# A change to a kernel

A Trainium2 kernel in Tile for eight cores. Each change is traced through the code before it is run; then its result is given, and at the end why.

## The inputs

From the reference program:

~~~python
D_MODEL = 2048
BATCH = 1
SEQ = 256
DEPTH = 1
CHUNK = 64
N_MEM = 256
MIX_WIDTH = D_MODEL
CONV_CH = MIX_WIDTH // 2
CONV_WIDTH = 31
SGU_CH = MIX_WIDTH - CONV_CH
SGU_GROUPS = 8
SGU_GROUP_DIM = SGU_CH // SGU_GROUPS
GMLP_CHUNK = 128
XA_HEADS = 4
XA_HEAD_DIM = D_MODEL // XA_HEADS
D_FF = 5632
MACARON_SCALE = 0.5
RMS_EPS = 1e-6
LN_EPS = 1e-5
kernel_name = "hybrid_conformer_conv_gmlp_macaron"
_drawn_inputs = setup_float32
def setup_float32(seed: int = 0) -> dict:
    key = jax.random.key(0)
    ks = jax.random.split(key, 32)
    L, D, F = DEPTH, D_MODEL, D_FF
    def nrm(k, shape, fan_in):
        return jax.random.normal(k, shape, jnp.float32) * (fan_in ** -0.5)
    def gain(k, shape):
        return 1.0 + 0.05 * jax.random.normal(k, shape, jnp.float32)
    def bias(k, shape, s=0.02):
        return s * jax.random.normal(k, shape, jnp.float32)
    return {
        "x": jax.random.normal(ks[0], (BATCH, SEQ, D), jnp.float32),
        "mem": jax.random.normal(ks[1], (BATCH, N_MEM, D), jnp.float32),
        "ffn1_norm": gain(ks[2], (L, D)),
        "ffn1_w_in": nrm(ks[3], (L, D, 2 * F), D),
        "ffn1_w_out": nrm(ks[4], (L, F, D), F),
        "mix_norm": gain(ks[5], (L, D)),
        "w_mix_in": nrm(ks[6], (L, D, 2 * CONV_CH + 2 * SGU_CH), D),
        "conv_w": nrm(ks[7], (L, CONV_WIDTH, CONV_CH), CONV_WIDTH),
        "conv_b": bias(ks[8], (L, CONV_CH)),
        "conv_ln_g": gain(ks[9], (L, CONV_CH)),
        "conv_ln_b": bias(ks[10], (L, CONV_CH)),
        "sgu_ln_g": gain(ks[11], (L, SGU_CH)),
        "sgu_ln_b": bias(ks[12], (L, SGU_CH)),
        "sgu_w": nrm(ks[13], (L, SGU_GROUPS, GMLP_CHUNK, GMLP_CHUNK), GMLP_CHUNK),
        "sgu_b": 1.0 + 0.1 * jax.random.normal(ks[14], (L, SGU_GROUPS, GMLP_CHUNK), jnp.float32),
        "out_norm_conv": gain(ks[15], (L, CONV_CH)),
        "out_norm_sgu": gain(ks[16], (L, SGU_CH)),
        "w_mix_out": nrm(ks[17], (L, MIX_WIDTH, D), MIX_WIDTH),
        "xattn_norm": gain(ks[18], (L, D)),
        "mem_norm": gain(ks[19], (L, D)),
        "w_q": nrm(ks[20], (L, D, D), D),
        "w_kv": nrm(ks[21], (L, D, 2 * D), D),
        "w_o": nrm(ks[22], (L, D, D), D),
        "ffn2_norm": gain(ks[23], (L, D)),
        "ffn2_w_in": nrm(ks[24], (L, D, 2 * F), D),
        "ffn2_w_out": nrm(ks[25], (L, F, D), F),
        "final_norm": gain(ks[26], (D,)),
    }
def setup_float32(seed=0):
    import zlib
    import numpy as np
    out = dict(_drawn_inputs(seed))
    spreads = {}
    factors = {'conv_b': 2.772,
     'conv_ln_b': 5.714,
     'sgu_ln_g': 3.541,
     'sgu_ln_b': 8.0,
     'xattn_norm': 8.0,
     'mem_norm': 8.0,
     'ffn2_norm': 3.941}
    for name, (base, spread) in spreads.items():
        noise = np.random.default_rng([zlib.crc32(name.encode()), seed]).standard_normal(out[name].shape)
        drawn = base * np.exp(spread * noise) if base else spread * noise
        out[name] = __import__('jax').numpy.asarray(drawn.astype(out[name].dtype))
    for name, factor in factors.items():
        out[name] = (out[name] * factor).astype(out[name].dtype)
    return out
def setup_inputs():
    return {k: jnp.asarray(v).astype(jnp.bfloat16) for k, v in setup_float32(0).items()}
~~~

## The kernel

This version passes the check below.

~~~python
from contextlib import ExitStack, contextmanager
import concourse.bass as bass
import concourse.tile as tile
from concourse import mybir
from concourse.masks import make_identity
BF = mybir.dt.bfloat16
H = mybir.dt.float16
F32 = mybir.dt.float32
I32 = mybir.dt.int32
ALU = mybir.AluOpType
ACTF = mybir.ActivationFunctionType
AX = mybir.AxisListType
GROUPS = [list(range(8))]
ALL8 = ("core_a", "core_b", "hbm")
D = 2048
KT = 16
FPC = 704
RMS_EPS = 1e-6
LN_EPS = 1e-5
def input_shard_spec():
    v = (None, ALL8)
    return {
        "ffn1_w_out": (None, ALL8, None),
        "ffn2_w_out": (None, ALL8, None),
        "mix_norm": v,
        "xattn_norm": v,
        "ffn2_norm": v,
        "final_norm": (ALL8,),
        "conv_w": (None, None, ALL8),
        "conv_b": v,
        "conv_ln_g": v,
        "conv_ln_b": v,
        "sgu_ln_g": v,
        "sgu_ln_b": v,
        "sgu_w": (None, ALL8, None, None),
        "sgu_b": (None, ALL8, None),
        "out_norm_conv": v,
        "out_norm_sgu": v,
        "w_mix_out": (None, None, ALL8),
        "w_q": (None, None, ("core_a", "core_b")),
        "w_o": (None, None, ALL8),
    }
BEHIND = {
    "rs1_0": 4.6,
    "e2_0": 0,
    "rs1_1": 4.4,
    "e2_1": 3,
    "e3_0": 4,
    "e4_0": 4,
    "ek": 3,
    "ev": 1.5,
    "e3_1": 3,
    "e5_0": 3,
    "e4_1": 3,
    "e6_0": 3,
    "e5_1": 3,
    "e7_0": 9,
    "e6_1": 3,
    "e7_1": 40,
}
class Plan:
    def __init__(self, dma):
        self.t, self.dma, self.on = 0.0, dma, False
        self.arr = {}
    def load(self, nm, dur, start):
        self.dma = max(self.dma, start) + dur
        self.arr[nm] = self.dma + 1.8
    def send(self, nm, dur, delta):
        self.dma = max(self.dma, self.t + delta) + dur
        self.arr[nm] = self.dma + 0.9
    def run(self, threads):
        live = []
        for prio, g in threads:
            lat, pe, tmin = next(g)
            live.append([max(lat, tmin), prio, pe, g])
        self.on = True
        while live:
            now = [x for x in live if x[0] <= self.t + 0.05]
            if not now:
                self.t = min(x[0] for x in live)
                continue
            x = min(now, key=lambda z: (0 if z[2] < 0.25 else z[1], z[0]))
            try:
                start = self.t
                lat, pe, tmin, *prio = next(x[3])
                print("STEP %.1f prio %d pe %.1f" % (start,x[1],x[2])); self.t = start + x[2]
                x[0], x[2] = max(self.t + lat, tmin), pe
                if prio:
                    x[1] = prio[0]
            except StopIteration:
                print("STEP %.1f prio %d pe %.1f" % (start,x[1],x[2])); self.t = start + x[2]
                live.remove(x)
def kernel(tc, ins, outs):
    nc = tc.nc
    V, A, G, T, S = nc.vector, nc.scalar, nc.gpsimd, nc.tensor, nc.sync
    ET = mybir.EngineType
    pid_s = S.partition_id()
    pid_v = V.partition_id()
    with ExitStack() as es:
        es.enter_context(nc.allow_non_contiguous_dma(reason="small vectors"))
        const = es.enter_context(tc.tile_pool(name="const", bufs=1))
        wpool = es.enter_context(tc.tile_pool(name="wpool", bufs=1))
        act = es.enter_context(tc.tile_pool(name="act", bufs=1))
        work = es.enter_context(tc.tile_pool(name="work", bufs=2))
        psA = es.enter_context(tc.tile_pool(name="psA", bufs=5, space=bass.MemoryType.PSUM))
        psB = es.enter_context(tc.tile_pool(name="psB", bufs=3, space=bass.MemoryType.PSUM))
        M = Plan(6.3)
        loads = []
        depth = [3]
        queue = []
        gate = [None]
        def after(i, on, why):
            tc.add_manual_dep(
                i.ins, on.ins.name, mybir.DependencyInfo(mybir.DependencyClass.Sync, mybir.DependencyReason.DATA), reason=why
            )
        def load(out, in_, nm=None):
            i = S.dma_start(out=out, in_=in_)
            if M.on:
                n = 1
                for d in in_.shape:
                    n *= d
                M.load(nm, n * 2 / 330e3 * (2 if in_.shape[-1] < 256 else 1), M.t + 1.5)
            if gate[0] is not None:
                after(i, gate[0], "behind a send")
            elif len(loads) >= depth[0]:
                after(i, loads[-depth[0]], "pace loads")
            loads.append(i); print("LOAD %s %.1f" % (nm, M.dma))
            return i
        vec1 = const.tile([16, 128], BF, name="vec1")
        S.dma_start(out=vec1[:], in_=ins["ffn1_norm"][0, :].rearrange("(k p) -> k p", p=128))
        xn_t = act.tile([128, 2, D], BF, name="xn", tag="natA")
        xn = [xn_t[:, 0, :], xn_t[:, 1, :]]
        load(xn[0], ins["x"][0, 0:128, :])
        idf = const.tile([128, 128], F32, name="idf")
        make_identity(nc, idf[:])
        idb = const.tile([128, 128], BF, name="idb")
        V.tensor_copy(out=idb[:], in_=idf[:])
        idh = const.tile([128, 128], H, name="idh")
        V.tensor_copy(out=idh[:], in_=idf[:])
        onesf = const.tile([128, 128], F32, name="onesf")
        V.memset(onesf[:], 1.0)
        onesb = const.tile([128, 128], BF, name="onesb")
        V.memset(onesb[:], 1.0)
        mhalf = const.tile([128, 2], F32, name="mhalf")
        V.memset(mhalf[:], -0.5)
        vecs = const.tile([64, 128], BF, name="vecs")
        V.memset(vecs[:], 0.0)
        apad = const.tile([128, 30 + 256], H, name="apad")
        V.memset(apad[:, 0:30], 0.0)
        sel = const.tile([128, 64], F32, name="sel")
        V.tensor_copy(out=sel[:], in_=idf[:, bass.ds((pid_v % 2) * 64, 64)])
        dummy = const.tile([128, 1], F32, name="dummy")
        SEG = [(0, 0, 256), (1, 0, 320), (0, 256, 448), (1, 320, 384)]
        OFF = [0, 256, 576, 1024]
        F0 = (0, 128, 320, 448, 576, 256)
        def ffn_loads(pre, w_in, w_out):
            wv = w_in[0].rearrange("(k p) f -> p k f", p=128)
            win, wout, todo = [], [], []
            def one_in(gu, c0, cn, off, kc):
                if len(win) <= kc:
                    win.append(wpool.tile([128, 8, 1408], BF, name=f"{pre}win{kc}", tag=f"win{kc}"))
                load(
                    win[kc][:, :, off : off + cn],
                    wv[:, kc * 8 : kc * 8 + 8, bass.ds(pid_s * FPC + (gu * 5632 + c0), cn)],
                    f"{pre}in{off}",
                )
            def one_out(k):
                kp = 128 if k < 5 else 64
                t = wpool.tile([128, D], BF, name=f"{pre}wout{k}", tag=f"wout{k}")
                if k == 5:
                    G.memset(t[64:128, :], 0.0)
                load(t[:kp, :], w_out[0, F0[k] : F0[k] + kp, :], f"{pre}out{k}")
                wout.append(t)
            for (gu, c0, cn), off in zip(SEG, OFF):
                for kc in range(2):
                    todo.append(lambda gu=gu, c0=c0, cn=cn, off=off, kc=kc: one_in(gu, c0, cn, off, kc))
            for k in range(6):
                todo.append(lambda k=k: one_out(k))
            return win, wout, todo
        win1, wout1, todo = ffn_loads("f1", ins["ffn1_w_in"], ins["ffn1_w_out"])
        todo[0]()
        todo[1]()
        load(xn[1], ins["x"][0, 128:256, :])
        for f in todo[2:]:
            f()
        xs_own = []
        for h in range(2):
            t = const.tile([128, 256], BF, name=f"xso{h}")
            S.dma_start(out=t[:], in_=ins["x"][0, h * 128 : (h + 1) * 128, bass.ds(pid_s * 256, 256)])
            xs_own.append(t)
        wmi = wpool.tile([128, KT, 4, 128], BF, name="wmi")
        wmiv = ins["w_mix_in"][0].rearrange("(k p) f -> p k f", p=128)
        def q_mi(b, c):
            load(wmi[:, c * 8 : c * 8 + 8, b, :], wmiv[:, c * 8 : c * 8 + 8, bass.ds(pid_s * 128 + b * 1024, 128)], f"wmi{b}")
        memn = wpool.tile([128, 2, D], BF, name="memn", tag="wk1")
        for h in range(2):
            load(memn[:, h, :], ins["mem"][0, h * 128 : (h + 1) * 128, :])
        for b in (1, 0):
            for c in range(2):
                q_mi(b, c)
        wkvv = ins["w_kv"][0].rearrange("(k p) f -> p k f", p=128)
        def get(nm, shape, tag, dt=BF):
            if nm not in w:
                w[nm] = wpool.tile(shape, dt, name=nm, tag=tag)
            return w[nm]
        def q_16(nm, tag, v, c):
            load(get(nm, [128, KT, 256], tag)[:, c * 8 : c * 8 + 8, :], v[:, c * 8 : c * 8 + 8, :], nm)
        def q_mo(b):
            v = ins["w_mix_out"][0].rearrange("(k p) f -> p k f", p=128)
            load(get(f"wmo{b}", [128, 8, 256], f"wout{4+b}")[:], v[:, b * 8 : b * 8 + 8, :], "wmo")
        def q_q(c):
            wqv = ins["w_q"][0].rearrange("(k p) f -> p k f", p=128)
            load(get(f"wq{c}", [128, 4, 512], f"wout{c}")[:], wqv[:, c * 4 : c * 4 + 4, :], "wq")
        wov = ins["w_o"][0].rearrange("(k p) f -> p k f", p=128)
        w = {}
        def two(fn, *a):
            for c in range(2):
                queue.append(lambda c=c: fn(*a, c))
        depth[0] = 2
        two(q_16, "wk", "wk0", wkvv[:, :, bass.ds(pid_s * 256, 256)])
        two(q_mi, 3)
        two(q_mi, 2)
        two(q_16, "wv", "wk1", wkvv[:, :, bass.ds(pid_s * 256 + 2048, 256)])
        two(q_mo)
        for c in range(4):
            queue.append(lambda c=c: q_q(c))
        two(q_16, "wo", "wk0", wov)
        vT = const.tile([128, 64], F32, name="vT")
        row = {}
        def gcol(nm, i):
            return vT[:, row[nm] + i : row[nm] + i + 1]
        def rpow(out, ss, scale, eps, n=1):
            p = ss.shape[0]
            V.tensor_scalar(out, ss, scale, eps, ALU.mult, ALU.add)
            G.tensor_tensor(out, out, mhalf[0:p, 0:n], ALU.pow)
        def transpose_q(src, gT, dst, h, q):
            pt = psB.tile([128, 4, 128], BF, name="npt", tag="s")
            for j in range(4):
                T.transpose(pt[:, j, :], src[:, (q * 4 + j) * 128 : (q * 4 + j + 1) * 128], idb[:])
            if q % 2 == 0:
                gb = gT[:, q * 4 : q * 4 + 4].unsqueeze(2).to_broadcast([128, 4, 128])
                V.tensor_tensor(dst[:, q * 4 : q * 4 + 4, h * 128 : (h + 1) * 128], pt[:], gb, ALU.mult)
            else:
                for j in range(4):
                    k = q * 4 + j
                    A.activation(dst[:, k, h * 128 : (h + 1) * 128], pt[:, j, :], ACTF.Copy, scale=gT[:, k : k + 1])
        def transpose_g(src, gT, dst, h):
            for q in range(4):
                transpose_q(src, gT, dst, h, q)
        def row_ss(src, r):
            jk = work.tile([128, D], BF, name="nxs", tag="big")
            ss = work.tile([128, 1], F32, name="nss")
            A.activation(jk[:], src, ACTF.Square, accum_out=ss[:])
            rpow(r, ss[:], 1.0 / D, RMS_EPS)
        ex, sem = {}, {}
        sent = set()
        cur = [None]
        @contextmanager
        def phase(stream, bufs):
            for nm, (shape, tag) in bufs.items():
                ex[nm] = act.tile(shape, H, name=nm, tag=tag)
            with tc.collective(
                replica_groups=GROUPS, shared_outs=[ex[n][:] for n in bufs], sems=len(bufs), stream=stream
            ) as c:
                sem.update(zip(bufs, c.sems))
                cur[0] = c
                yield
        def send(nm, src, last, pattern, delta, n):
            ensure(nm)
            inc = cur[0].remote_dma_broadcast_einops(ex[nm][:].bitcast(I32), src.bitcast(I32), remote_sem=sem[nm], **pattern)
            cur[0].wait_inc(sem[nm], inc, acquire=[ex[nm][:]])
            print("SEND %s t %.1f start %.1f arr" % (nm, M.t, max(M.dma, M.t+delta)), end=" "); M.send(nm, n * 0.00142 * 2, delta)
            print("%.1f" % M.arr[nm]); end = M.dma + BEHIND.get(nm, 0)
            gate[0] = last
            i = 0
            while queue and M.dma < end - 0.8:
                if i == 4:
                    gate[0] = None
                queue.pop(0)()
                i += 1
            gate[0] = None
        def gather(nm, src, last, delta):
            send(nm, src, last, {"repeat": "R p f -> S p R f"}, delta, src.shape[1])
        def a2a(nm, src, last, delta):
            send(nm, src, last, {"rearrange": "R p S f -> S p R f"}, delta, src.shape[2])
        def await_(*nms):
            while any(n not in M.arr for n in nms):
                yield (0.3, 0, 0)
        def in_mm(win, xk, ps, off):
            for k in range(KT):
                T.matmul(ps, win[k // 8][:, k % 8, off : off + 128], xk(k), start=(k == 0), stop=(k == KT - 1))
        def off_g(f):
            return f * 128 if f < 2 else 640 + (f - 2) * 128
        def off_u(f):
            return 256 + f * 128 if f < 2 else 1024 + (f - 2) * 128
        def new_hid():
            hid = work.tile([128, 6, 128], H, name="hid")
            V.memset(hid[64:128, 5, :], 0.0)
            return hid
        def hid_evac(hid, f, gp, up, Rb):
            n = 128 if f < 5 else 64
            g = work.tile([128, 128], F32, name="ff_g", tag="w512", bufs=8)
            V.tensor_tensor(g[:n, :], gp, Rb[:n, :], ALU.mult)
            u = work.tile([128, 128], F32, name="ff_u", tag="w512", bufs=8)
            V.tensor_tensor(u[:n, :], up, Rb[:n, :], ALU.mult)
            th = work.tile([128, 128], F32, name="ff_th", tag="w512", bufs=8)
            A.activation(th[:n, :], g[:n, :], ACTF.Tanh, scale=0.5)
            V.tensor_tensor(u[:n, :], g[:n, :], u[:n, :], ALU.mult)
            V.scalar_tensor_tensor(hid[:n, f, :], th[:n, :], 1.0, u[:n, :], ALU.add, ALU.mult)
        def ffn_tile(win, xk, Rb, hid, f):
            ps = psA.tile([128, 2, 128], F32, name="ffps", tag="a")
            if f < 5:
                in_mm(win, xk, ps[:, 0, :], off_g(f))
                in_mm(win, xk, ps[:, 1, :], off_u(f))
                hid_evac(hid, f, ps[:, 0, :], ps[:, 1, :], Rb)
            else:
                in_mm(win, xk, ps[:, 0, :], 512)
                hid_evac(hid, f, ps[64:128, 0, :], ps[0:64, 0, :], Rb)
        def out_T(wout, hid, send, q):
            ps = psA.tile([128, 4, 128], F32, name="fops", tag="a")
            for c in range(4):
                ct = q * 4 + c
                for k in range(6):
                    T.matmul(ps[:, c, :], wout[k][:, ct * 128 : ct * 128 + 128], hid[:, k, :], start=(k == 0), stop=(k == 5))
            return A.copy(send[:, q * 4 : q * 4 + 4, :], ps[:])
        def out_N(wout, hid, send, q):
            ps = psA.tile([128, 512], F32, name="fops2", tag="a")
            for k in range(6):
                T.matmul(ps[:], hid[:, k, :], wout[k][:, q * 512 : q * 512 + 512], start=(k == 0), stop=(k == 5))
            return A.copy(send[:, q * 512 : q * 512 + 512], ps[:])
        def sum8(nm):
            r = ex[nm]
            t1 = work.tile([128, 4, 256], H, name="s8a", tag="w2k")
            V.tensor_tensor(t1[:], r[:, 0:4, :], r[:, 4:8, :], ALU.add)
            t2 = work.tile([128, 2, 256], H, name="s8b", tag="w1k", bufs=5)
            V.tensor_tensor(t2[:], t1[:, 0:2, :], t1[:, 2:4, :], ALU.add)
            t3 = work.tile([128, 256], F32, name="s8c", tag="w1k", bufs=5)
            V.tensor_tensor(t3[:], t2[:, 0, :], t2[:, 1, :], ALU.add)
            return t3
        def x_pay(x, gname):
            pay = work.tile([128, 258], H, name="xpay", tag="pay", bufs=3)
            sq = work.tile([128, 2, 128], BF, name="xsq", tag="w512", bufs=8)
            A.activation(sq[:], x[:], ACTF.Square)
            for c in range(2):
                V.tensor_scalar(pay[:, c * 128 : c * 128 + 128], x[:, c, :], gcol(gname, c), None, ALU.mult)
            return pay, sq
        def x_send(pay, sq, nm):
            ps = psB.tile([128, 1], F32, name="ssps", tag="s")
            for c in range(2):
                T.matmul(ps[:], sq[:, c, :], onesb[:, 0:1], start=(c == 0), stop=(c == 1))
            last = V.tensor_copy(out=pay[:, 256:258].bitcast(F32), in_=ps[:])
            gather(nm, pay[:], last, 0.9)
        def recv_stat(nm, c0, n):
            st = work.tile([128, n], F32, name=f"rst{n}")
            v = ex[nm][:, :, c0 : c0 + 2 * n].bitcast(F32).rearrange("p r s -> p s r")
            V.tensor_reduce(out=st[:], in_=v, axis=AX.X, op=ALU.add)
            return st
        def bcast_rows(cols, n):
            dg = work.tile([128, 2, 128], F32, name="bdg", tag="w1k", bufs=5)
            for i in range(n):
                V.tensor_scalar(dg[:, i, :], idf[:], cols[:, i : i + 1], None, ALU.mult)
            ps = psB.tile([128, 2, 128], F32, name="bps", tag="s")
            T.matmul(ps[:, 0:n, :], onesf[:], dg[:, 0:n, :], start=True, stop=True)
            return ps
        def recv_x(nm):
            st = recv_stat(nm, 256, 1)
            r = work.tile([128, 1], F32, name="rx")
            rpow(r[:], st[:], 1.0 / D, RMS_EPS)
            e = ex[nm]
            def xk(k):
                return e[:, k // 2, (k % 2) * 128 : (k % 2) * 128 + 128]
            return xk, r
        def rb_of(r):
            ps = bcast_rows(r, 1)
            Rb = work.tile([128, 128], F32, name="Rb")
            A.copy(Rb[:], ps[:, 0, :])
            return Rb
        x1, x2, x3, x3n, Rx, hid1, xres = {}, {}, {}, {}, {}, {}, {}
        xT = act.tile([128, KT, 256], H, name="xT", tag="xT")
        g1T = const.tile([128, 16], F32, name="g1T")
        gch = const.tile([128, 1], F32, name="gch")
        diag = const.tile([128, 31, 128], BF, name="diag")
        swT = const.tile([128, 128], BF, name="swT")
        kown = const.tile([128, 4, 256], H, name="kown")
        Bt = const.tile([128, 8, 256], H, name="Bt")
        def xk1(h):
            return lambda k: xT[:, k, h * 128 : (h + 1) * 128]
        def small_loads():
            r0 = 0
            for nm, src, n in [
                ("mem", ins["mem_norm"][0, :], 16),
                ("mix", ins["mix_norm"][0, :], 2),
                ("xattn", ins["xattn_norm"][0, :], 2),
                ("ffn2", ins["ffn2_norm"][0, :], 2),
                ("gconv", ins["out_norm_conv"][0, :], 1),
                ("gsgu", ins["out_norm_sgu"][0, :], 1),
            ]:
                G.dma_start(out=vecs[r0 : r0 + n, :], in_=src.rearrange("(k p) -> k p", p=128))
                row[nm] = r0
                r0 += n
            G.dma_start(out=vecs[r0 : r0 + 31, :], in_=ins["conv_w"][0, :, :])
            row["convw"] = r0
            def bload(nm, src, n):
                t = const.tile([128, n], BF, name=nm)
                G.dma_start(out=t[:], in_=src.partition_broadcast(128))
                w[nm] = t
            w["sw"] = const.tile([128, 128], BF, name="sw")
            G.dma_start(out=w["sw"][:], in_=ins["sgu_w"][0, 0, :, :])
            for nm, src in [("cb", ins["conv_b"][:, :]), ("sb", ins["sgu_b"][0, :, :])]:
                w[nm] = const.tile([128, 128], BF, name=nm)
                G.memset(w[nm][:], 0.0)
                G.dma_start(out=w[nm][0:1, :], in_=src)
            bload("clg", ins["conv_ln_g"][0, :], 128)
            bload("clb", ins["conv_ln_b"][0, :], 128)
            bload("slg", ins["sgu_ln_g"][0, :], 128)
            bload("slb", ins["sgu_ln_b"][0, :], 128)
            bload("gfin", ins["final_norm"][:], 256)
        def late_consts():
            pv = psB.tile([128, 64], BF, name="pv", tag="s")
            T.transpose(pv[:], vecs[:], idb[0:64, 0:64])
            V.tensor_copy(out=vT[:], in_=pv[:])
            V.tensor_scalar(gch[:], gcol("gconv", 0), 0.5, None, ALU.mult)
            psw = psB.tile([128, 128], BF, name="psw", tag="s")
            T.transpose(psw[:], w["sw"][:], idb[:])
            V.tensor_copy(out=swT[:], in_=psw[:])
            V.memset(swT[64:128, 0:64], 0.0)
        def residuals():
            for h in range(2):
                pt = psB.tile([128, 2, 128], BF, name="xrp", tag="s")
                for c in range(2):
                    T.transpose(pt[:, c, :], xs_own[h][:, c * 128 : (c + 1) * 128], idb[:])
                t = const.tile([128, 2, 128], F32, name=f"xres{h}")
                V.tensor_copy(out=t[:], in_=pt[:])
                xres[h] = t
        def diags(a, b):
            for k in range(a, b):
                V.tensor_scalar(diag[:, k, :], idb[:], gcol("convw", k), 0.5, ALU.mult, ALU.mult)
        def ffn1():
            yield (0, 0.3, 0)
            pv1 = psB.tile([128, 16], BF, name="pv1", tag="s")
            T.transpose(pv1[:], vec1[:], idb[0:16, 0:16])
            V.tensor_copy(out=g1T[:], in_=pv1[:])
            rr = work.tile([128, 2], F32, name="xrr")
            for h in range(2):
                hid1[h] = new_hid()
            ps = {}
            def gates(h, fs):
                for f in fs:
                    ps[h, f] = psA.tile([128, 2, 128], F32, name="ffps", tag="a")
                    in_mm(win1, xk1(h), ps[h, f][:, 0, :], off_g(f))
            def ups(h, fs):
                for f in fs:
                    in_mm(win1, xk1(h), ps[h, f][:, 1, :], off_u(f))
                    hid_evac(hid1[h], f, ps[h, f][:, 0, :], ps[h, f][:, 1, :], Rx[h])
            transpose_g(xn[0], g1T, xT, 0)
            row_ss(xn[0], rr[:, 0:1])
            gates(0, (0, 1))
            transpose_g(xn[1], g1T, xT, 1)
            row_ss(xn[1], rr[:, 1:2])
            small_loads()
            gates(1, (0, 1))
            for h in range(2):
                Rx[h] = rb_of(rr[:, h : h + 1])
            ups(0, (0, 1))
            ups(1, (0, 1))
            gates(0, (2, 3, 4))
            for h in range(2):
                ffn_tile(win1, xk1(h), Rx[h], hid1[h], 5)
            late_consts()
            ups(0, (2, 3, 4))
            for h, f in ((1, 2), (1, 3), (1, 4)):
                ffn_tile(win1, xk1(h), Rx[h], hid1[h], f)
            residuals()
            A.activation(dummy[:], mhalf[:, 0:1], ACTF.Gelu)
            for h in range(2):
                snd = work.tile([128, 16, 128], H, name="rs_send", tag="big")
                for q in range(4):
                    yield (0, 1.6, 0)
                    last = out_T(wout1, hid1[h], snd, q)
                    diags((h * 4 + q) * 4, min(31, (h * 4 + q) * 4 + 4))
                yield (0, 0, 0)
                a2a(f"rs1_{h}", snd[:].rearrange("p (s c) t -> p s (c t)", s=8), last, 1.1)
            w["ffn1"] = True
            yield (0, 0, 0)
        mixst = {}
        def chain(h):
            yield (0, 0, 0)
            while f"rs1_{h}" not in M.arr:
                yield (0.3, 0, 0)
            yield (0, 0, M.arr[f"rs1_{h}"])
            t3 = sum8(f"rs1_{h}")
            x = act.tile([128, 2, 128], F32, name=f"x1_{h}", tag=f"x{h}", bufs=2)
            V.scalar_tensor_tensor(x[:].rearrange("p c t -> p (c t)"), t3[:], 0.25, xres[h][:].rearrange("p c t -> p (c t)"), ALU.mult, ALU.add)
            x1[h] = x
            pay, sq = x_pay(x, "mix")
            yield (2.6, 0.1, 0)
            x_send(pay, sq, f"e2_{h}")
            yield (0, 2.1, M.arr[f"e2_{h}"])
            xk, r = recv_x(f"e2_{h}")
            pg = psA.tile([128, 2, 128], F32, name="mig", tag="a")
            for b in (1, 0):
                for k in range(KT):
                    T.matmul(pg[:, b, :], wmi[:, k, b, :], xk(k), start=(k == 0), stop=(k == KT - 1))
            Rb = rb_of(r)
            t = work.tile([128, 2, 128], F32, name="mi_t", tag="w1k", bufs=5)
            V.tensor_tensor(t[:], pg[:], Rb[:].unsqueeze(1).to_broadcast([128, 2, 128]), ALU.mult)
            th = work.tile([128, 128], F32, name="mi_th", tag="w512", bufs=8)
            A.activation(th[:], t[:, 1, :], ACTF.Tanh, scale=0.5)
            V.scalar_tensor_tensor(apad[:, 30 + h * 128 : 30 + h * 128 + 128], th[:], 1.0, t[:, 0, :], ALU.add, ALU.mult)
            st = work.tile([128, 4], F32, name="mi_st")
            yield (1.5, 2.1, 0)
            pc = psB.tile([128, 128], F32, name="cps", tag="s")
            T.matmul(pc[:], onesb[:], w["cb"][:], start=True, stop=False)
            for k in range(31):
                T.matmul(pc[:], apad[:, h * 128 + k : h * 128 + k + 128], diag[:, k, :], start=False, stop=(k == 30))
            cs = work.tile([128, 128], F32, name="mi_cs")
            A.activation(cs[:], pc[:], ACTF.Identity, accum_out=st[:, 0:1])
            jk2 = work.tile([128, 128], F32, name="mi_jk", tag="w512", bufs=8)
            A.activation(jk2[:], cs[:], ACTF.Square, accum_out=st[:, 1:2])
            yield from await_("wmi3")
            yield (0, 1.05, M.arr["wmi3"])
            pu = psA.tile([128, 2, 128], F32, name="miu", tag="a")
            for k in range(KT):
                T.matmul(pu[:, 0, :], xk(k), wmi[:, k, 3, :], start=(k == 0), stop=(k == KT - 1))
            vs = work.tile([128, 128], F32, name="mi_vs")
            A.activation(vs[:], pu[:, 0, :], ACTF.Gelu, scale=r[:], accum_out=st[:, 2:3])
            jk = work.tile([128, 128], F32, name="mi_jk", tag="w512", bufs=8)
            last = A.activation(jk[:], vs[:], ACTF.Square, accum_out=st[:, 3:4])
            gather(f"e3_{h}", st[:].bitcast(H), last, 2.6)
            yield from await_("wmi2")
            yield (0, 1.05, M.arr["wmi2"])
            for k in range(KT):
                T.matmul(pu[:, 1, :], wmi[:, k, 2, :], xk(k), start=(k == 0), stop=(k == KT - 1))
            us = work.tile([128, 128], F32, name="mi_us")
            V.tensor_tensor(us[:], pu[:, 1, :], Rb[:], ALU.mult)
            A.activation(us[:], us[:], ACTF.Gelu)
            if h == 1:
                A.activation(dummy[:], mhalf[:, 0:1], ACTF.Exp)
            yield (0, 0, M.arr[f"e3_{h}"])
            s4 = recv_stat(f"e3_{h}", 0, 4)
            mv = work.tile([128, 2, 2], F32, name="mm_mv")
            V.tensor_scalar(mv[:].rearrange("p a b -> p (a b)"), s4[:], 1.0 / 1024, None, ALU.mult)
            mu = mv[:, :, 0]
            var = work.tile([128, 2], F32, name="mm_var")
            V.tensor_tensor(var[:], mu, mu, ALU.mult)
            V.tensor_tensor(var[:], mv[:, :, 1], var[:], ALU.subtract)
            rs = work.tile([128, 2], F32, name="mm_rs")
            rpow(rs[:], var[:], 1.0, LN_EPS, 2)
            pay = work.tile([128, 260], H, name="ypay", tag="pay", bufs=3)
            vn = work.tile([128, 128], F32, name="mm_vn", tag="w512", bufs=8)
            V.tensor_scalar(vn[:], vs[:], mv[:, 1, 0:1], rs[:, 1:2], ALU.subtract, ALU.mult)
            V.tensor_tensor(vn[:], vn[:], w["slg"][:], ALU.mult)
            vb = work.tile([128, 128], H, name="mm_vb", tag="w512", bufs=8)
            V.tensor_tensor(vb[:], vn[:], w["slb"][:], ALU.add)
            yield (2.8, 0.2, 0)
            pm = psB.tile([128, 128], F32, name="mmps", tag="s")
            T.matmul(pm[:], onesb[:], w["sb"][:], start=True, stop=False)
            T.matmul(pm[:], vb[:], swT[:], start=False, stop=True)
            yb = work.tile([128, 128], F32, name="mm_yb", tag="w512", bufs=8)
            V.tensor_tensor(yb[:], pm[:], us[:], ALU.mult)
            sq = work.tile([128, 128], BF, name="mm_sq", tag="w512", bufs=8)
            A.activation(sq[:], yb[:], ACTF.Square)
            V.tensor_scalar(pay[:, 128:256], yb[:], gcol("gsgu", 0), None, ALU.mult)
            sst = work.tile([128, 2], F32, name="mm_ss")
            z = work.tile([128, 128], F32, name="mm_z", tag="w512", bufs=8)
            V.tensor_scalar(z[:], cs[:], mv[:, 0, 0:1], rs[:, 0:1], ALU.subtract, ALU.mult)
            V.tensor_tensor(z[:], z[:], w["clg"][:], ALU.mult)
            V.tensor_tensor(z[:], z[:], w["clb"][:], ALU.add)
            th = work.tile([128, 128], F32, name="mm_th", tag="w512", bufs=8)
            A.activation(th[:], z[:], ACTF.Tanh, scale=0.5)
            y2 = work.tile([128, 128], H, name="mm_y2", tag="w512", bufs=8)
            V.scalar_tensor_tensor(y2[:], th[:], 1.0, z[:], ALU.add, ALU.mult)
            jk = work.tile([128, 128], F32, name="mi_jk", tag="w512", bufs=8)
            A.activation(jk[:], y2[:], ACTF.Square, scale=0.5, accum_out=sst[:, 0:1])
            yield (2.2, 0.2, 0)
            pss = psB.tile([128, 1], F32, name="ssps", tag="s")
            T.matmul(pss[:], sq[:], onesb[:, 0:1], start=True, stop=True)
            pt = psB.tile([128, 128], H, name="mmpt", tag="s")
            T.transpose(pt[:], y2[:], idh[:])
            V.tensor_scalar(pay[:, 0:128], pt[:], gch[:], None, ALU.mult)
            V.tensor_copy(out=sst[:, 1:2], in_=pss[:])
            last = V.tensor_copy(out=pay[:, 256:260].bitcast(F32), in_=sst[:])
            gather(f"e4_{h}", pay[:], last, 1.4)
            yield from await_("wmo")
            yield (0, 2.1, max(M.arr[f"e4_{h}"], M.arr["wmo"]))
            e = ex[f"e4_{h}"]
            st = recv_stat(f"e4_{h}", 256, 2)
            r = work.tile([128, 2], F32, name="mo_r")
            rpow(r[:], st[:], 1.0 / 1024, RMS_EPS, 2)
            ps = psA.tile([128, 2, 2, 128], F32, name="mops", tag="a")
            for c in range(2):
                for b in range(2):
                    for R in range(8):
                        T.matmul(ps[:, c, b, :], w[f"wmo{b}"][:, R, c * 128 : c * 128 + 128], e[:, R, b * 128 : b * 128 + 128], start=(R == 0), stop=(R == 7))
            pb = bcast_rows(r, 2)
            Rb = work.tile([128, 2, 128], F32, name="mo_Rb", tag="w1k", bufs=5)
            A.copy(Rb[:], pb[:])
            t = work.tile([128, 2, 2, 128], F32, name="mo_t", tag="w2k")
            for c in range(2):
                V.tensor_tensor(t[:, c, :, :], ps[:, c, :, :], Rb[:], ALU.mult)
            x = act.tile([128, 2, 128], F32, name=f"x2_{h}", tag=f"x{h}", bufs=2)
            V.tensor_tensor(x[:], t[:, :, 0, :], t[:, :, 1, :], ALU.add)
            V.tensor_tensor(x[:], x[:], x1[h][:], ALU.add)
            x2[h] = x
            pay, sq = x_pay(x, "xattn")
            yield (3.6, 0.1, 0)
            x_send(pay, sq, f"e5_{h}")
            yield from await_("wq")
            yield (0.5, 2.2, max(M.arr[f"e5_{h}"] + 0.5, M.arr["wq"]))
            nm = f"e5_{h}"
            e = ex[nm]
            xq = work.tile([128, KT, 64], H, name="xq", tag="w2k")
            src = e[:, :, 0:256].rearrange("p r (j t) -> p r j t", j=2)
            for j in range(2):
                V.tensor_copy(out=xq[:].rearrange("p (r j) t -> p r j t", j=2)[:, :, j, :], in_=src[:, :, j, bass.ds((pid_v % 2) * 64, 64)])
            st = recv_stat(nm, 256, 1)
            psq = psA.tile([128, 4, 64], F32, name="atq", tag="a")
            for dt in range(4):
                for k in range(KT):
                    w["q%d" % h] = True
                    T.matmul(psq[:, dt, :], w[f"wq{k // 4}"][:, k % 4, dt * 128 : dt * 128 + 128], xq[:, k, :], start=(k == 0), stop=(k == KT - 1))
            ps1 = psB.tile([64, 1], F32, name="atp1", tag="s")
            T.matmul(ps1[:], sel[:], st[:], start=True, stop=True)
            qT = work.tile([128, 4, 64], H, name="qT", tag="w512", bufs=8)
            V.tensor_copy(out=qT[:], in_=psq[:])
            r = work.tile([64, 1], F32, name="at_r")
            rpow(r[:], ps1[:], 512.0 / D, 512.0 * RMS_EPS)
            yield from await_("ek")
            yield (0.6, 0.4, M.arr["ek"])
            if "kown" not in w:
                w["kown"] = True
                h2 = (pid_v // 2) * 2
                V.tensor_copy(out=kown[:].rearrange("p (a b) m -> p a (b m)", a=2), in_=ex["ek"][:, bass.ds(h2, 2), :])
            pss = psB.tile([64, 256], F32, name="atps", tag="s")
            for dt in range(4):
                T.matmul(pss[:], qT[:, dt, :], kown[:, dt, :], start=(dt == 0), stop=(dt == 3))
            mx = work.tile([64, 1], F32, name="at_mx")
            V.reduce_max(out=mx[:], in_=pss[:], axis=AX.X)
            nb = work.tile([64, 1], F32, name="at_nb")
            V.tensor_scalar(nb[:], mx[:], r[:], -1.0, ALU.mult, ALU.mult)
            ee = work.tile([64, 256], F32, name="at_e", tag="w1k", bufs=5)
            sm = work.tile([64, 1], F32, name="at_sm")
            A.activation(ee[:], pss[:], ACTF.Exp, bias=nb[:], scale=r[:], accum_out=sm[:])
            rc = work.tile([64, 1], F32, name="at_rc")
            V.reciprocal(out=rc[:], in_=sm[:])
            P = work.tile([64, 256], H, name="at_P", tag="w512", bufs=8)
            V.tensor_scalar(P[:], ee[:], rc[:], None, ALU.mult)
            yield (2.3, 0.2, 0)
            pt = psB.tile([128, 2, 64], H, name="atpt", tag="s")
            for mt in range(2):
                T.transpose(pt[:, mt, :], P[:, mt * 128 : mt * 128 + 128], idh[0:64, 0:64])
            pay = work.tile([128, 128], H, name="ppay", tag="pay", bufs=3)
            last = V.tensor_copy(out=pay[:], in_=pt[:].rearrange("p a b -> p (a b)"))
            gather(f"e6_{h}", pay[:], last, 1.0)
            yield (0, 1.1, M.arr[f"e6_{h}"])
            while not w.get("B"):
                yield (0.5, 1.1, 0)
            e = ex[f"e6_{h}"][:].rearrange("p (hh tq) (mt t) -> p hh tq mt t", tq=2, mt=2)
            ps = psA.tile([128, 2, 128], F32, name="aops", tag="a")
            for c in range(2):
                i = 0
                for hh in range(4):
                    for mt in range(2):
                        T.matmul(ps[:, c, :], Bt[:, hh * 2 + mt, c * 128 : c * 128 + 128], e[:, hh, :, mt, :], start=(i == 0), stop=(i == 7))
                        i += 1
            x = act.tile([128, 2, 128], F32, name=f"x3_{h}", tag=f"x{h}", bufs=2)
            V.tensor_tensor(x[:], ps[:], x2[h][:], ALU.add)
            x3[h] = x
            pay, sq = x_pay(x, "ffn2")
            yield (1.2, 0.2, 0)
            x_send(pay, sq, f"e7_{h}")
            pt = psB.tile([128, 2, 128], F32, name="x3p", tag="s")
            for c in range(2):
                T.transpose(pt[:, c, :], x[:, c, :], idf[:])
            t = act.tile([128, 256], F32, name=f"x3n_{h}")
            A.copy(t[:], pt[:].rearrange("p c t -> p (c t)"))
            x3n[h] = t
            yield (0, 0.1, M.arr[f"e7_{h}"] + 0.3, 5 + h)
            xk, r = recv_x(f"e7_{h}")
            hid = new_hid()
            for f in (0, 1, 5, 2, 3, 4):
                need = f"f2in{256 if f < 2 else 576 if f == 5 else 1024}"
                yield from await_(need)
                yield (0, 2.1 if f < 5 else 1.1, M.arr[need])
                if f == 0:
                    Rb2 = rb_of(r)
                ffn_tile(win2, xk, Rb2, hid, f)
            snd = work.tile([128, D], H, name="rs_send", tag="big")
            for q in range(4):
                yield from await_("f2out5")
                yield (0.2, 1.6, M.arr["f2out5"])
                last = out_N(wout2, hid, snd, q)
            yield (0, 0, 0)
            a2a(f"rs2_{h}", snd[:].rearrange("p (s c) -> p s c", s=8), last, 1.1)
            yield (0, 0, M.arr[f"rs2_{h}"])
            t3 = sum8(f"rs2_{h}")
            x4 = work.tile([128, 256], F32, name="x4", tag="w1k", bufs=5)
            V.scalar_tensor_tensor(x4[:], t3[:], 0.25, x3n[h][:], ALU.mult, ALU.add)
            pay = work.tile([128, 258], H, name="fpay", tag="pay", bufs=3)
            jk = work.tile([128, 256], BF, name="fjk", tag="w512", bufs=8)
            ss = work.tile([128, 1], F32, name="fss")
            A.activation(jk[:], x4[:], ACTF.Square, accum_out=ss[:])
            V.tensor_tensor(pay[:, 0:256], x4[:], w["gfin"][:], ALU.mult)
            last = V.tensor_copy(out=pay[:, 256:258].bitcast(F32), in_=ss[:])
            gather(f"e9_{h}", pay[:], last, 3.0)
            yield (0, 0, M.arr[f"e9_{h}"])
            st = recv_stat(f"e9_{h}", 256, 1)
            r = work.tile([128, 1], F32, name="fr")
            rpow(r[:], st[:], 1.0 / D, RMS_EPS)
            o = work.tile([128, 8, 256], BF, name="fo", tag="big")
            V.tensor_scalar(o[:], ex[f"e9_{h}"][:, :, 0:256], r[:], None, ALU.mult)
            S.dma_start(out=outs[0][0, h * 128 : (h + 1) * 128, :], in_=o[:].rearrange("p r c -> p (r c)"))
        def kv_mm(wk_, ps, dt, c):
            for k in range(c * 8, c * 8 + 8):
                T.matmul(ps[:, dt, :], wk_[:, k, dt * 128 : dt * 128 + 128], w["memT"][:, k, :], start=(k == 0), stop=(k == KT - 1))
        def memory():
            yield (0, 0, 0.3)
            memT = wpool.tile([128, KT, 256], H, name="memT", tag="win1")
            w["memT"] = memT
            rm = work.tile([128, 2], F32, name="mrr")
            sm = work.tile([128, 2, 4], F32, name="msm")
            for q in range(8):
                yield (0, 0, 1.5 + q * 0.8)
                jk = work.tile([128, 512], BF, name="msq", tag="w1k", bufs=5)
                A.activation(jk[:], memn[:, q // 4, (q % 4) * 512 : (q % 4) * 512 + 512], ACTF.Square, accum_out=sm[:, q // 4, q % 4 : q % 4 + 1])
            V.tensor_reduce(out=rm[:], in_=sm[:], axis=AX.X, op=ALU.add)
            rpow(rm[:], rm[:], 1.0 / D, RMS_EPS, 2)
            yield (0, 0, 10)
            for q in range(8):
                yield (0.3, 0.3, 0)
                transpose_q(memn[:, q // 4, :], vT[:, row["mem"] : row["mem"] + 16], memT, q // 4, q % 4)
            for b, nm in ((0, "ek"), (1, "ev")):
                ps = psA.tile([128, 2, 256], F32, name="kvps", tag="a")
                for dt in range(2):
                    for c in range(2):
                        need = "wv" if b else "wk"
                        yield from await_(need)
                        yield (0, 1.05, M.arr[need])
                        kv_mm(w["wk"] if b == 0 else w["wv"], ps, dt, c)
                if b == 0:
                    pb = bcast_rows(rm, 2)
                    Rm = work.tile([128, 256], F32, name="Rm", tag="Rm", bufs=1)
                    A.copy(Rm[:], pb[:].rearrange("p a t -> p (a t)"))
                t = work.tile([128, 2, 256], H, name="kvt")
                last = V.tensor_tensor(t[:], ps[:], Rm[:].unsqueeze(1).to_broadcast([128, 2, 256]), ALU.mult)
                gather(nm, t[:].rearrange("p d m -> p (d m)"), last, 1.3)
            w["ev_sent"] = True
        def make_B():
            yield (0, 0, 0)
            yield from await_("ev", "wo")
            yield (0, 1.0, max(M.arr["ev"], M.arr["wo"]))
            vall = ex["ev"][:].rearrange("p r (d m) -> p r d m", d=2)
            for hh in range(4):
                ps = psA.tile([128, 2, 256], F32, name="Bps", tag="a")
                for mt in range(2):
                    i = 0
                    for R in (2 * hh, 2 * hh + 1):
                        for dt in range(2):
                            T.matmul(ps[:, mt, :], vall[:, R, dt, mt * 128 : mt * 128 + 128], w["wo"][:, R * 2 + dt, :], start=(i == 0), stop=(i == 3))
                            i += 1
                A.copy(Bt[:, hh * 2 : hh * 2 + 2, :], ps[:])
                if hh < 3:
                    yield (0, 1.0, 0)
            w["B"] = True
        SCHED = [
            ("p1", {
                "rs1_0": ([128, 8, 256], "s0"),
                "rs1_1": ([128, 8, 256], "s1"),
                "e2_0": ([128, 8, 258], "s2"),
                "e2_1": ([128, 8, 258], "s3"),
                "e3_0": ([128, 8, 8], "t0"),
                "e3_1": ([128, 8, 8], "t1"),
                "ek": ([128, 8, 512], "natA"),
                "ev": ([128, 8, 512], "xT"),
                "e4_0": ([128, 8, 260], "s4"),
                "e5_0": ([128, 8, 258], "s5"),
            }),
            ("p2", {
                "e4_1": ([128, 8, 260], "s3"),
                "e6_0": ([128, 8, 128], "u0"),
                "e5_1": ([128, 8, 258], "s0"),
                "e7_0": ([128, 8, 258], "s1"),
                "e6_1": ([128, 8, 128], "u1"),
                "e7_1": ([128, 8, 258], "s2"),
            }),
            ("p3", {
                "rs2_0": ([128, 8, 256], "s3"),
                "e9_0": ([128, 8, 258], "s4"),
                "rs2_1": ([128, 8, 256], "s5"),
                "e9_1": ([128, 8, 258], "s0"),
            }),
        ]
        open_ctx = []
        def ensure(nm):
            while nm not in ex:
                if open_ctx:
                    open_ctx.pop().__exit__(None, None, None)
                stream, bufs = SCHED.pop(0)
                c = phase(stream, bufs)
                c.__enter__()
                open_ctx.append(c)
        win2, wout2, todo2 = ffn_loads("f2", ins["ffn2_w_in"], ins["ffn2_w_out"])
        queue += todo2
        with tc.manual_schedule():
            M.run([(3, ffn1()), (0, chain(0)), (2, chain(1)), (1, memory()), (4, make_B())])
            open_ctx.pop().__exit__(None, None, None)
~~~

## The check

Each version is built for the chip and then run in the instruction-level simulator with its race detector on. The run must end, and the outputs must be finite and agree with the reference within bounds. A version can fail by a data race, a semaphore race, a deadlock, NaN or inf, wrong values, a read of memory that it has not written, or a refusal by the build. The simulator fills memory that was never written with NaN and refuses most reads of bytes that still belong to an earlier tile. Tile gives a tile its slot at its first write; tiles of one tag take their slots in the order in which the code first writes them, while other ready work may be reordered; a deadlock over slots is found when the kernel is built.

## Change 1, to the kernel above

~~~diff
--- before.py
+++ after.py
@@ -41,14 +41,14 @@
         "w_o": (None, None, ALL8),
     }
 BEHIND = {
-    "rs1_0": 4.6,
-    "e2_0": 0,
-    "rs1_1": 4.4,
+    "rs1_0": 6,
+    "e2_0": 3,
+    "ek": 1.5,
+    "ev": 1.5,
+    "rs1_1": 3,
+    "e3_0": 3,
     "e2_1": 3,
-    "e3_0": 4,
-    "e4_0": 4,
-    "ek": 3,
-    "ev": 1.5,
+    "e4_0": 3,
     "e3_1": 3,
     "e5_0": 3,
     "e4_1": 3,
@@ -192,12 +192,6 @@
         wmiv = ins["w_mix_in"][0].rearrange("(k p) f -> p k f", p=128)
         def q_mi(b, c):
             load(wmi[:, c * 8 : c * 8 + 8, b, :], wmiv[:, c * 8 : c * 8 + 8, bass.ds(pid_s * 128 + b * 1024, 128)], f"wmi{b}")
-        memn = wpool.tile([128, 2, D], BF, name="memn", tag="wk1")
-        for h in range(2):
-            load(memn[:, h, :], ins["mem"][0, h * 128 : (h + 1) * 128, :])
-        for b in (1, 0):
-            for c in range(2):
-                q_mi(b, c)
         wkvv = ins["w_kv"][0].rearrange("(k p) f -> p k f", p=128)
         def get(nm, shape, tag, dt=BF):
             if nm not in w:
@@ -216,15 +210,21 @@
         def two(fn, *a):
             for c in range(2):
                 queue.append(lambda c=c: fn(*a, c))
+        memn = act.tile([128, 2, D], BF, name="memn", tag="natA")
+        for h in range(2):
+            load(memn[:, h, :], ins["mem"][0, h * 128 : (h + 1) * 128, :])
+        for nm, tag, off in (("wk", "wk0", 0), ("wv", "wk1", 2048)):
+            for c in range(2):
+                q_16(nm, tag, wkvv[:, :, bass.ds(pid_s * 256 + off, 256)], c)
         depth[0] = 2
-        two(q_16, "wk", "wk0", wkvv[:, :, bass.ds(pid_s * 256, 256)])
+        two(q_mi, 1)
+        two(q_mi, 0)
         two(q_mi, 3)
         two(q_mi, 2)
-        two(q_16, "wv", "wk1", wkvv[:, :, bass.ds(pid_s * 256 + 2048, 256)])
         two(q_mo)
+        two(q_16, "wo", "wk0", wov)
         for c in range(4):
             queue.append(lambda c=c: q_q(c))
-        two(q_16, "wo", "wk0", wov)
         vT = const.tile([128, 64], F32, name="vT")
         row = {}
         def gcol(nm, i):
@@ -258,7 +258,7 @@
         @contextmanager
         def phase(stream, bufs):
             for nm, (shape, tag) in bufs.items():
-                ex[nm] = act.tile(shape, H, name=nm, tag=tag)
+                ex[nm] = (wpool if tag.startswith("win") else act).tile(shape, H, name=nm, tag=tag)
             with tc.collective(
                 replica_groups=GROUPS, shared_outs=[ex[n][:] for n in bufs], sems=len(bufs), stream=stream
             ) as c:
@@ -477,10 +477,12 @@
                 for q in range(4):
                     yield (0, 1.6, 0)
                     last = out_T(wout1, hid1[h], snd, q)
-                    diags((h * 4 + q) * 4, min(31, (h * 4 + q) * 4 + 4))
+                    if h == 0:
+                        diags(q * 8, min(31, q * 8 + 8))
                 yield (0, 0, 0)
                 a2a(f"rs1_{h}", snd[:].rearrange("p (s c) t -> p s (c t)", s=8), last, 1.1)
-            w["ffn1"] = True
+                if h == 0:
+                    yield from memory()
             yield (0, 0, 0)
         mixst = {}
         def chain(h):
@@ -713,40 +715,42 @@
         def kv_mm(wk_, ps, dt, c):
             for k in range(c * 8, c * 8 + 8):
                 T.matmul(ps[:, dt, :], wk_[:, k, dt * 128 : dt * 128 + 128], w["memT"][:, k, :], start=(k == 0), stop=(k == KT - 1))
+        def memory_ss():
+            for q in range(8):
+                yield (0, 0, 2.5 + q * 0.8)
+                if q == 0:
+                    w["rm"] = work.tile([128, 2], F32, name="mrr")
+                    sm = work.tile([128, 2, 4], F32, name="msm")
+                jk = work.tile([128, 512], BF, name="msq", tag="w1k", bufs=5)
+                A.activation(jk[:], memn[:, q // 4, (q % 4) * 512 : (q % 4) * 512 + 512], ACTF.Square, accum_out=sm[:, q // 4, q % 4 : q % 4 + 1])
+            V.tensor_reduce(out=w["rm"][:], in_=sm[:], axis=AX.X, op=ALU.add)
+            rpow(w["rm"][:], w["rm"][:], 1.0 / D, RMS_EPS, 2)
         def memory():
-            yield (0, 0, 0.3)
             memT = wpool.tile([128, KT, 256], H, name="memT", tag="win1")
             w["memT"] = memT
-            rm = work.tile([128, 2], F32, name="mrr")
-            sm = work.tile([128, 2, 4], F32, name="msm")
             for q in range(8):
-                yield (0, 0, 1.5 + q * 0.8)
-                jk = work.tile([128, 512], BF, name="msq", tag="w1k", bufs=5)
-                A.activation(jk[:], memn[:, q // 4, (q % 4) * 512 : (q % 4) * 512 + 512], ACTF.Square, accum_out=sm[:, q // 4, q % 4 : q % 4 + 1])
-            V.tensor_reduce(out=rm[:], in_=sm[:], axis=AX.X, op=ALU.add)
-            rpow(rm[:], rm[:], 1.0 / D, RMS_EPS, 2)
-            yield (0, 0, 10)
-            for q in range(8):
-                yield (0.3, 0.3, 0)
+                yield (0.2, 0.3, 0)
                 transpose_q(memn[:, q // 4, :], vT[:, row["mem"] : row["mem"] + 16], memT, q // 4, q % 4)
-            for b, nm in ((0, "ek"), (1, "ev")):
+            yield from kv(0)
+        def kv(b):
+            for b, nm in [((0, "ek"), (1, "ev"))[b]]:
                 ps = psA.tile([128, 2, 256], F32, name="kvps", tag="a")
                 for dt in range(2):
                     for c in range(2):
-                        need = "wv" if b else "wk"
-                        yield from await_(need)
-                        yield (0, 1.05, M.arr[need])
+                        yield (0.3 if b == 0 else 0, 1.05, 0)
                         kv_mm(w["wk"] if b == 0 else w["wv"], ps, dt, c)
                 if b == 0:
-                    pb = bcast_rows(rm, 2)
-                    Rm = work.tile([128, 256], F32, name="Rm", tag="Rm", bufs=1)
+                    pb = bcast_rows(w["rm"], 2)
+                    w["Rm"] = Rm = work.tile([128, 256], F32, name="Rm", tag="Rm", bufs=1)
                     A.copy(Rm[:], pb[:].rearrange("p a t -> p (a t)"))
                 t = work.tile([128, 2, 256], H, name="kvt")
-                last = V.tensor_tensor(t[:], ps[:], Rm[:].unsqueeze(1).to_broadcast([128, 2, 256]), ALU.mult)
+                last = V.tensor_tensor(t[:], ps[:], w["Rm"][:].unsqueeze(1).to_broadcast([128, 2, 256]), ALU.mult)
                 gather(nm, t[:].rearrange("p d m -> p (d m)"), last, 1.3)
-            w["ev_sent"] = True
         def make_B():
             yield (0, 0, 0)
+            yield from await_("rs1_1")
+            yield from kv(1)
+            yield (0, 0, 0, 4)
             yield from await_("ev", "wo")
             yield (0, 1.0, max(M.arr["ev"], M.arr["wo"]))
             vall = ex["ev"][:].rearrange("p r (d m) -> p r d m", d=2)
@@ -770,7 +774,7 @@
                 "e2_1": ([128, 8, 258], "s3"),
                 "e3_0": ([128, 8, 8], "t0"),
                 "e3_1": ([128, 8, 8], "t1"),
-                "ek": ([128, 8, 512], "natA"),
+                "ek": ([128, 8, 512], "win0"),
                 "ev": ([128, 8, 512], "xT"),
                 "e4_0": ([128, 8, 260], "s4"),
                 "e5_0": ([128, 8, 258], "s5"),
@@ -802,5 +806,5 @@
         win2, wout2, todo2 = ffn_loads("f2", ins["ffn2_w_in"], ins["ffn2_w_out"])
         queue += todo2
         with tc.manual_schedule():
-            M.run([(3, ffn1()), (0, chain(0)), (2, chain(1)), (1, memory()), (4, make_B())])
+            M.run([(3, ffn1()), (0, chain(0)), (2, chain(1)), (1, memory_ss()), (1, make_B())])
             open_ctx.pop().__exit__(None, None, None)
~~~

### Trace

1. Hunks in diff order.
 - `BEHIND`: new load budgets per send.
 - `memn`: leaves tag `wk1` for `act` tag `natA` (8 KiB, shared with `xn`). Its loads, and those of `wk` (`wk0`) and `wv` (`wk1`), are issued before the run. `q_mi(1)` and `q_mi(0)` become queued; `wo` moves ahead of `wq`.
 - `phase`: a tag starting with `win` comes from `wpool`.
 - `ffn1`: all diagonals are built in h=0; `memory()` runs between the halves.
 - `memory` splits into `memory_ss`, `memory` and `kv(b)`; `make_B` runs `kv(1)`.
 - `ek`: `natA` becomes `win0`. The thread list changes.

2. Names. `q_16` reaches `get`, which uses `w`. The new calls stand after `w = {}` and `two`, and `wkvv` is already bound. `w["ffn1"]` and `w["ev_sent"]` have no printed reader. `yield (0, 0, 0, 4)` fits `lat, pe, tmin, *prio`, and the first yield of each thread is a triple. In `kv`, the list `[((0, "ek"), (1, "ev"))[b]]` is evaluated before `b` is rebound. All legal.

3. Can `memn` in `natA` deadlock with `xn`? Its load is written before the readers of `xn`, so it waits on SP for their end. Those readers need `vec1`, `idb`, the x loads and, between them on TensorE, `win1`; every one of these is loaded ahead of `memn`. The squares of `memn` run on ScalarE, a strict FIFO in the Trainium skill's PSUM page, so they must be written after the ScalarE readers of `xn`. In `M.run` at t=0 both chains and `make_B` only yield 0.3. Then `ffn1` runs from its first yield to the `yield (0, 1.6, 0)` of `out_T`, which writes both `transpose_g` and both `row_ss`. `memory_ss` has tmin 2.5. So the squares come later and no cycle forms.

4. Who writes `rm` before `bcast_rows(w["rm"], 2)`? `memory_ss` has tmin 2.5, 3.3, ..., 8.1, resumes for the last time near 8.1, and after q=7 reduces `sm` and calls `rpow`. `rs1_0` goes out near 6.7, the eight transposes take until about 10.7, and four `kv_mm` steps to about 16. The read is later than the write.

5. Are `wmi1` and `wmi0` loaded before `mig`, which has no await for them? One load is 128·8·128·2/330e3·2 = 1.59. `rs1_0` has budget 6, so pops occur at offsets 0, 1.59, 3.18 and 4.77, all below 5.2: four pops, exactly b=1 and b=0, both halves. `mig` follows `e2_0`, hence later. Closed.

6. `M.arr` is set by the first half of a pair, so a partial pair could let a reader run before its second load is written. Pops per budget 3: offsets 0 and 1.59 below 2.2, two. Budget 1.5: one. After `rs1_0` and `e2_0` at least 6 items are out, so `wmi3` is complete. `e3_0` makes 8, so `wmi2` is complete. `e4_0` makes 10, so both `wmo` are out. These hold without `ek`.

7. `wo` is items 11 and 12. Before `ev` the count is 4+2+1 = 7 plus twos: 9, 11 or 13. `ev` adds one, giving 10, 12 or 14, and further sends add two. `make_B` awaits `wo` only after its own `ev`, so it never sees item 11 without 12. `wq` is items 13 to 16, needed after `e5_0`. By then `rs1_0` 4, `e2_0` 2, `ek` 1, `rs1_1` 2, `ev` 1, `e3_0` 2, `e2_1` 2, `e4_0` 2, `e3_1` 2 and `e5_0` 2 make 20. `e2_1` follows `rs1_1` by a few units, well ahead of `e5_0`. All four tiles exist.

8. The `f2` pairs. Items 17 to 20 go out in twos (1.59, 1.99). Items 21 to 23 cost 2.78, 2.78 and 2.38, one per budget of 3. `e7_0` has budget 9, limit 8.2. Even starting at item 22 its offsets 0, 2.78, 5.16 and 7.54 pop 22 to 25, past the last input half (24). `f2out5` is awaited by name and is a single load. No unwritten half is reached.

9. `ek` in `win0`. It takes 8 KiB of a slot of 8·1408·2 = 22528 bytes. `phase` is first entered at the send of `rs1_0`, after every `in_mm` of both halves has been written, so old weights have no later reader. The next owner is `f2win0`, whose load may be written before the copy `V.tensor_copy(out=kown[...], in_=ex["ek"]...)`. SP then waits for that copy. Does the copy need a load behind it on SP? It follows `e5_0`, `wq` and `ek`; `wq` is items 13 to 16, ahead of item 17. The engine issuing the remote sends is not printed; loads are tied to a send through a dependency on `last`, so the shown lines put no send behind that load. No cycle follows from the printed code.

10. `memT` in `win1`: its first write comes after the last `in_mm`. `kv(1)` reads it in `make_B`, and `f2win1` waits for that release. `wv` now stays alone in `wk1`; `wo` takes `wk0` after `kv(0)`, which is written before item 11 is popped. If `wmo0` is popped before the h=1 `out_T`, its slot wait ends with those matmuls, which need no later load.

11. PSUM: `kvps` is 2·256·4 = 2048 bytes, one bank. Tiles held across yields are one `kvps` and two `miu`, leaving two of five slots for `mops`, `fops` and `mig`. Within `kvps` the dt=0 group ends (k=15) before dt=1 starts, so the clear of bits by `start`, which covers the whole bank as the Trainium skill's PSUM page says, hits no open group.

12. Diagonals: q·8 to min(31, q·8+8) gives 0-8, 8-16, 16-24 and 24-31, all 31, written before any convolution. `Rm` is written in `kv(0)` and read in `kv(1)`, which starts only after `rs1_1`, itself after `ek`. Space does not grow: `natA` and `wk1` keep 8 KiB.

13. Weighing: no certain fault is met. The riskiest new access is `memn` loaded into `natA` ahead of the written readers of `xn`; it closes by the slot wait and by tmin `2.5 + q * 0.8`. The `win0` reuse is second. The forecast is that the version passes, with some doubt about slot waits at the build.

Verdict before the run: it passes the check (chance of passing: 70 in 100).

### Result

The version passed the check.

## Why change 1 passed

A near version read memory that it had not written, or went out of bounds:

~~~text
concourse.bass_interp.WorkerFailure: Worker process crashed during simulation: 1 (exit code 1), 2 (exit code 1), 3 (exit code 1), 4 (exit code 1), 5 (exit code 1), 6 (exit code 1)
Worker 1 raised RuntimeError: Attempt to read data for sbuf tensor diag_184 (id: 36) accessed memory that's uninitialized
(The other workers' errors are in this exception's `raised`, and on stderr.)
~~~

From that version to this one:

~~~diff
--- before.py
+++ after.py
@@ -478,5 +478,6 @@
                     yield (0, 1.6, 0)
                     last = out_T(wout1, hid1[h], snd, q)
-                    diags((h * 4 + q) * 4, min(31, (h * 4 + q) * 4 + 4))
+                    if h == 0:
+                        diags(q * 8, min(31, q * 8 + 8))
                 yield (0, 0, 0)
                 a2a(f"rs1_{h}", snd[:].rearrange("p (s c) t -> p s (c t)", s=8), last, 1.1)
@@ -731,5 +732,7 @@
                 yield (0.2, 0.3, 0)
                 transpose_q(memn[:, q // 4, :], vT[:, row["mem"] : row["mem"] + 16], memT, q // 4, q % 4)
-            for b, nm in ((0, "ek"), (1, "ev")):
+            yield from kv(0)
+        def kv(b):
+            for b, nm in [((0, "ek"), (1, "ev"))[b]]:
                 ps = psA.tile([128, 2, 256], F32, name="kvps", tag="a")
                 for dt in range(2):
@@ -739,11 +742,14 @@
                 if b == 0:
                     pb = bcast_rows(w["rm"], 2)
-                    Rm = work.tile([128, 256], F32, name="Rm", tag="Rm", bufs=1)
+                    w["Rm"] = Rm = work.tile([128, 256], F32, name="Rm", tag="Rm", bufs=1)
                     A.copy(Rm[:], pb[:].rearrange("p a t -> p (a t)"))
                 t = work.tile([128, 2, 256], H, name="kvt")
-                last = V.tensor_tensor(t[:], ps[:], Rm[:].unsqueeze(1).to_broadcast([128, 2, 256]), ALU.mult)
+                last = V.tensor_tensor(t[:], ps[:], w["Rm"][:].unsqueeze(1).to_broadcast([128, 2, 256]), ALU.mult)
                 gather(nm, t[:].rearrange("p d m -> p (d m)"), last, 1.3)
         def make_B():
             yield (0, 0, 0)
+            yield from await_("rs1_1")
+            yield from kv(1)
+            yield (0, 0, 0, 4)
             yield from await_("ev", "wo")
             yield (0, 1.0, max(M.arr["ev"], M.arr["wo"]))
@@ -801,4 +807,4 @@
         queue += todo2
         with tc.manual_schedule():
-            M.run([(3, ffn1()), (0, chain(0)), (2, chain(1)), (1, memory_ss()), (4, make_B())])
+            M.run([(3, ffn1()), (0, chain(0)), (2, chain(1)), (1, memory_ss()), (1, make_B())])
             open_ctx.pop().__exit__(None, None, None)
~~~

The place most easily broken is `diag`. `memory()` now runs inside `ffn1`, between the two halves, so `ffn1` reaches its second `out_T` loop much later, while `chain(0)` needs only `rs1_0` and `e2_0` before its convolution reads `diag[:, k, :]` for k from 0 to 30.

The near version kept `diags((h * 4 + q) * 4, min(31, (h * 4 + q) * 4 + 4))`. There half 0 writes only diagonals 0 to 15, and 16 to 30 wait for half 1. `chain(0)` has priority 0 against 3 for `ffn1`, so its convolution could be written into the program before them. Tile orders a read only behind writes already written, and the message names `diag_184` as uninitialized.

The passing version writes `diags(q * 8, min(31, q * 8 + 8))` under `if h == 0:`: 0-8, 8-16, 16-24, 24-31, all 31 before the send of `rs1_0`, which every convolution follows. In the kernel before the change no `memory()` stood between the halves, so half 1's diagonals came soon enough.

The near version also computed `ev` inside `memory()`, lengthening the gap; moving it to `make_B` shortens it. The rule that decides, no read of unwritten memory, is the checker's; the order of writing comes from the code.

On a chip. No chip run of this version is shown, and a pass in the simulator leaves that open.

The trace in hindsight. The forecast was right. Step 12 decided it: all 31 diagonals are "written before any convolution", though it does not say that the `memory()` between the halves makes this necessary.

Step 11's list of tiles held across yields, "one `kvps` and two `miu`", stands, though it gives no reason for one `kvps`: `kv(1)` awaits `rs1_1`, which is sent after `kv(0)` has ended, so only one is held at a time. `psq` (`atq`) is copied to `qT` before its yield, so it does not count.

Step 9 rests partly on lines not printed, the engine of the sends. The pass settles the doubt about slot waits at the build.

To carry over. When work is inserted between two halves of a thread whose pieces are ordered by a planner, check that everything other threads read is written before the point that releases them, not in the half now delayed.
